# A change to a kernel

A Trainium2 kernel in raw Bass. Each change is traced through the code before it is run; then its result is given, and at the end why.

## The inputs

From the reference program:

~~~python
D_MODEL = 1024
BATCH = 1
SEQ = 1024
DEPTH = 2
DEC_BATCH = 8
DEC_SEQ = 4
PAST_LEN = 512
PAGE_SIZE = 128
N_A_LAYERS = DEPTH // 2
N_B_LAYERS = DEPTH - N_A_LAYERS
SSM_GROUP = 16
SSM_GROUPS = D_MODEL // SSM_GROUP
SSM_STATE = 64
DT_MIN = 0.001
DT_MAX = 0.1
N_HEADS = 8
HEAD_DIM = D_MODEL // (2 * N_HEADS)
V_DIM = 2 * HEAD_DIM
Q_DIM = N_HEADS * 2 * HEAD_DIM
KV_DIM = Q_DIM + N_HEADS * V_DIM
D_FF = 4 * D_MODEL
NUM_BUCKETS = 32
MAX_DISTANCE = 128
Q_BLOCK = 128
N_MOD = 6
ALPHA = (2.0 * DEPTH) ** 0.25
BETA = (8.0 * DEPTH) ** -0.25
LN_EPS = 1e-5
NEG_INF = -1e30
kernel_name = "yoco_s5_diffattn_decoder_step"
~~~

The reference program's inputs, by name, type and shape:

~~~text
x_prompt: float32 [1, 1024, 1024]
x_sample: float32 [8, 4, 1024]
state_ssm_re: float32 [1, 8, 64, 64]
state_ssm_im: float32 [1, 8, 64, 64]
cache_k: float32 [40, 128, 8, 2, 64]
cache_v: float32 [40, 128, 8, 128]
page_table: int32 [8, 4]
c_prompt: float32 [1, 1024]
c_sample: float32 [8, 1024]
rel_bias: float32 [32, 8]
w_ada: float32 [2, 1024, 6144]
b_ada: float32 [2, 6144]
ln_g: float32 [2, 2, 1024]
ln_b: float32 [2, 2, 1024]
ssm_lam_re: float32 [1, 64, 64]
ssm_lam_im: float32 [1, 64, 64]
ssm_log_dt: float32 [1, 64]
ssm_b_re: float32 [1, 64, 64, 16]
ssm_b_im: float32 [1, 64, 64, 16]
ssm_c_re: float32 [1, 64, 16, 64]
ssm_c_im: float32 [1, 64, 16, 64]
ssm_d: float32 [1, 1024]
ssm_w_glu_a: float32 [1, 1024, 1024]
ssm_w_glu_b: float32 [1, 1024, 1024]
w_ada_kv: float32 [1024, 2048]
b_ada_kv: float32 [2048]
w_kv: float32 [1024, 2048]
attn_w_q: float32 [1, 1024, 1024]
attn_lam: float32 [1, 4, 64]
attn_subln_g: float32 [1, 128]
attn_w_o: float32 [1, 1024, 1024]
mlp_w1: float32 [2, 1024, 4096]
mlp_w2: float32 [2, 4096, 1024]
~~~

## The kernel

This version passes the check below. Parts that the changes do not touch are left out, as marked.

~~~python
import math
from contextlib import ExitStack, contextmanager
import numpy as np
import concourse.bass as bass
from concourse import mybir
F32 = mybir.dt.float32
F32R = mybir.dt.float32r
I32 = mybir.dt.int32
ALU = mybir.AluOpType
ACT = mybir.ActivationFunctionType
AX = mybir.AxisListType
P = 128
D = 1024
KT = D // P
SEQ = 1024
NB, ST = 8, 4
NS = NB * ST
NT = SEQ + NS
NCH = 3
CH = NT // NCH
LASTP = SEQ - 2 * CH
NC9 = 1 + NB
G, GC, NP = 64, 16, 64
GB = P // GC
L = 8
NCK = SEQ // L
H, HD, VD = 8, 64, 128
DFF = 4096
PAGE = 128
PAST = 512
NPG = PAST // PAGE
NPHYS = 40
# ... lines 33 to 37 left out
WC = 256
FM = 1152
NPOW = L + 1
# ... lines 41 to 43 left out
class Chain:
    def __init__(self, eng, sem):
        self.eng, self.sem, self.n, self.base = eng, sem, 0, 0
    def __call__(self, ins):
        self.n += 1
        ins.then_inc(self.sem, 1)
        self.eng.wait_ge(self.sem, self.base + self.n)
    def turn(self, i, per_turn, before=0):
        self.base, self.n = i * per_turn + before, 0
@contextmanager
def semaphores(nc):
    taken = []
    def take(name):
        taken.append(nc.alloc_semaphore(name=name))
        return taken[-1]
    yield take
    nc.clear_and_free_semaphores(taken)
    nc.all_engine_barrier()
# ... lines 62 to 70 stand in the diff
    out[32] = (dist < 0)
    return out
def constants():
    ident = np.eye(P, dtype=np.float32)
    swap = np.roll(ident, P // 2, axis=1)
    flip = ident[::-1].copy()
    select = np.zeros((P, GB, L, GC), np.float32)
# ... lines 78 to 80 left out
    comb = np.zeros((H, 2, ST, H, ST), np.float32)
    for h in range(H):
# ... lines 83 to 88 left out
def params_block(nc, a, m):
    MAG = 12582912.0
    with ExitStack() as c:
        sb = lambda n, s, d=F32: c.enter_context(nc.sbuf_tensor(n, s, d, side="right"))
# ... lines 93 to 110 left out
        S = lambda n: signal(n)
# ... lines 112 to 114 left out
        blk = c.enter_context(nc.Block())
        n_tables = 0
        @blk.sync
        def _(sp):
            for out, src in ((lamr, a["ssm_lam_re"][0]), (lami, a["ssm_lam_im"][0]),
                             (logdt, a["ssm_log_dt"].rearrange("l (g o) -> (l g) o", o=1))):
                sp.dma_start(out[:], src).then_inc(small_in, 16)
# ... lines 122 to 133 left out
            for half, (x, y) in enumerate((("ssm_c_re", "ssm_c_im"), ("ssm_c_im", "ssm_c_re"))):
                dst = (crow, crowx)[half]
# ... lines 136 to 138 left out
            for half, (x, y) in enumerate((("state_ssm_re", "state_ssm_im"), ("state_ssm_im", "state_ssm_re"))):
                dst = (hrow, hrowx)[half]
# ... lines 141 to 145 left out
            for out, src in tables:
                sp.dma_start(out, src).then_inc(tables_in, 16)
# ... lines 148 to 153 left out
        def _(pool):
            for n, (dst, value) in enumerate(((m.ones[:], 1.0 / D), (m.onesv[:], 1.0 / VD), (eps[:], LN_EPS),
                                              (relx[32:33, :], NEG))):
                pool.memset(dst, value).then_inc(relx_set, 1)
                pool.wait_ge(relx_set, n + 1)
        @blk.scalar
        def _(act):
            act.wait_ge(angle_ready, 1)
            act.activation(tmp[:, 1, 0:NP], tmp[:, 0, 0:NP], ACT.Sin).then_inc(trig_done, 1)
            act.activation(tmp[:, 3, 0:NP], tmp[:, 2, 0:NP], ACT.Sin).then_inc(trig_done, 1)
            act.wait_ge(tables_in, 16 * n_tables)
            act.activation(csig[:], cond[:], ACT.Sigmoid).then_inc(silu_half, 1)
        @blk.vector
        def _(v):
# ... lines 168 to 266 left out
            def out(dst, src):
# ... lines 268 to 270 left out
                v.tensor_copy(dst, src).then_inc(turned_out, 1)
# ... lines 272 to 304 left out
        def _(pe):
# ... lines 306 to 315 left out
            pe.transpose(m.ps[:, 6, 0:112], brows1[:], m.ident[0:112, 0:112]).then_inc(turned, 1)
            pe.transpose(m.ps[:, 7, 0:65], brows2[:], m.ident[0:65, 0:65]).then_inc(turned, 1)
# ... lines 318 to 339 left out
def ada_block(nc, a, m):
    NSL = D // WC
    with ExitStack() as c:
        sb = lambda n, s, d=F32: c.enter_context(nc.sbuf_tensor(n, s, d, side="right"))
        wada = sb("wada", [P, 2 * NSL, KT, WC])
        signal = c.enter_context(semaphores(nc))
        S = lambda n: signal(n)
        landed = [S(f"a_landed{i}") for i in range(2 * NSL)]
        used, stored, dve_chain = S("a_used"), S("a_stored"), S("a_dve")
        spread_done, spread_out, rows_ready = S("a_spread"), S("a_spread_out"), S("a_rows")
        xs_in, xs_done, xs_out = S("a_xs_in"), S("a_xs_done"), S("a_xs_out")
# ... lines 351 to 365 stand in the diff
        @blk.tensor
        def _(pe):
            pe.sem_inc(used, 2 * NSL)
            for _, first, pairs in runs:
                with pe.Fori(0, pairs) as i:
                    for j in range(2):
                        pe.wait_ge(stored, (i + first) * 2 + j + 1)
                        for s in range(NSL):
                            slot = j * NSL + s
                            pe.wait_ge(landed[slot], (i + first + 1) * 16)
                            for mm in range(WC // P):
                                t = s * (WC // P) + mm
# ... lines 378 to 381 left out
                            q.then_inc(used, 1)
# ... lines 383 to 393 left out
        def _(v):
            ch = Chain(v, dve_chain)
            tt, ts = v.tensor_tensor, v.tensor_scalar
            v.sem_inc(stored, 2)
            for _, first, pairs in runs:
                with v.Fori(0, pairs) as i:
                    for j in range(2):
                        n = (i + first) * 2 + j
                        v.wait_ge(used, n * NSL + 3 * NSL)
# ... lines 403 to 436 left out
def ssm_block(nc, a, m):
    with ExitStack() as c:
        sb = lambda n, s, d=F32: c.enter_context(nc.sbuf_tensor(n, s, d, side="right"))
        signal = c.enter_context(semaphores(nc))
        S = lambda n: signal(n)
# ... lines 442 to 445 left out
        wt, v1, v2 = sb("wt", [P, GB, L, GC]), sb("v1", [P, GB, NPOW, GC]), sb("v2", [P, GB, L, GC])
# ... lines 447 to 451 left out
        pb, qb = sb("pb", [P, GB, NCK + 1]), sb("qb", [P, GB, NCK + 1])
# ... lines 453 to 464 left out
        blk = c.enter_context(nc.Block())
        @blk.sync
        def _(sp):
            xin = a["x_prompt"][0].rearrange("(c t) f -> c t f", t=L)
            sp.wait_ge(zero_ready, 5)
            with sp.Fori(0, KT) as i:
                cols = bass.ds(i * P, P)
                sp.wait_ge(g_turned, i + 1)
                sp.dma_start(xnat[:], xin[:, :, cols]).then_inc(x_in, 16)
                sp.dma_start(xsh[:, ST:L, :], a["s_xs"][:, :, cols]).then_inc(xs_in, 16)
# ... lines 475 to 480 left out
            for half, re in ((0, "re"), (1, "im")):
                cols = slice(half * NP, (half + 1) * NP)
                sp.dma_start(a[f"o_ssm_{re}_prompt"][0, 0], sout[:, 0, cols]).then_inc(st_out, 16)
                sp.dma_start(a[f"o_ssm_{re}_sample"][0].rearrange("b g p -> g b p"),
                             sout[:, 1:NC9, cols]).then_inc(st_out, 16)
            sp.wait_ge(st_out, 64)
        @blk.gpsimd
        def _(pool):
# ... lines 489 to 491 left out
            for n, (dst, value) in enumerate(zeros):
                pool.memset(dst, value).then_inc(zero_ready, 1)
                pool.wait_ge(zero_ready, n + 1)
            PER = 3 * NROT
            with pool.Fori(0, KT) as i:
# ... lines 497 to 509 left out
                pool.sem_inc(rot_ready, 1)
# ... lines 511 to 671 left out
class Stream:
    def __init__(self, nc, c, name):
        sb = lambda n, d=F32: c.enter_context(nc.sbuf_tensor(f"{name}_{n}", [P, 2, KT * WC], d))
        self.raw, self.hi, self.lo = sb("wraw"), sb("whi", F32R), sb("wlo", F32R)
    def sems(self, nc, c, name):
        signal = c.enter_context(semaphores(nc))
        S = lambda n: signal(f"{name}_{n}")
        self.landed = [S("landed0"), S("landed1")]
        self.hi_ready, self.lo_ready = S("hi_ready"), S("lo_ready")
    def load(self, sp, n, slot, src, parts=KT):
# ... lines 682 to 686 left out
    def cut_hi(self, act, slot, landed, done=None, count=None):
# ... lines 688 to 719 left out
def residual_block(nc, a, m):
    with ExitStack() as c:
        rows = c.enter_context(nc.sbuf_tensor("r_rows", [P, 2, D], F32, side="right"))
        signal = c.enter_context(semaphores(nc))
        S = lambda n: signal(n)
        landed, turned, copied = [S("r_landed0"), S("r_landed1")], S("r_turned"), S("r_copied")
        blk = c.enter_context(nc.Block())
# ... lines 727 to 729 left out
        def _(sp):
            for t, (src, n) in enumerate(tiles):
                if t >= 2:
                    sp.wait_ge(turned, t - 1)
                sp.dma_start(rows[0:n, t % 2, :], src).then_inc(landed[t % 2], 16)
        @blk.tensor
        def _(pe):
            for t, (_, n) in enumerate(tiles):
                pe.wait_ge(landed[t % 2], 16 * (t // 2 + 1))
                if t >= 4:
                    pe.wait_ge(copied, t - 3)
                for k in range(KT):
                    q = pe.transpose(m.ps[:, 2 * (t % 4) + k // 4, (k % 4) * P:(k % 4) * P + n],
                                     rows[0:n, t % 2, k * P:(k + 1) * P], m.ident[0:n, 0:n])
                q.then_inc(turned, 1)
        @blk.scalar
        def _(act):
            for t, (_, n) in enumerate(tiles):
                act.wait_ge(turned, t + 1)
                act.mul(m.x[:, :, t * P:t * P + n],
                        m.ps[:, 2 * (t % 4):2 * (t % 4) + 2, :].rearrange("p u (k q) -> p (u k) q", q=P)[:, :, 0:n],
                        ALPHA).then_inc(copied, 1)
def glu_block(nc, a, m, st):
    with ExitStack() as c:
        sb = lambda n, s, d=F32: c.enter_context(nc.sbuf_tensor(n, s, d, side="right"))
        signal = c.enter_context(semaphores(nc))
        S = lambda n: signal(n)
        sig, prod, tmp = sb("g_sig", [P, 2, CH]), sb("g_prod", [P, 2, CH]), sb("g_tmp", [P, NS])
        st.sems(nc, c, "g")
        pair_done, sig_ready, pair_out, chain = S("g_pair"), S("g_sig_ready"), S("g_out"), S("g_dve")
        blk = c.enter_context(nc.Block())
# ... lines 761 to 763 left out
        def _(sp):
            with sp.Fori(0, TURNS) as i:
                for j in range(2):
                    sp.wait_ge(st.hi_ready, i * 2 + j + 1)
                    sp.wait_ge(st.lo_ready, i * 2 + j + 1)
                    for dst, src in zip(halves(st.raw[:, j]), (a["ssm_w_glu_a"], a["ssm_w_glu_b"])):
                        sp.dma_start(dst, src[0].rearrange("(k p) n -> p k n", p=P)[:, :, bass.ds(i * WC + j * P, P)]
                                     ).then_inc(st.landed[j], 16)
        @blk.gpsimd
        def _(pool):
            st.start_lo(pool)
            with pool.Fori(0, TURNS) as i:
                for j in range(2):
                    st.cut_lo(pool, i * 2 + j, j)
# ... lines 778 to 794 left out
        def _(v):
            ch = Chain(v, chain)
            v.sem_inc(pair_out, 3)
            with v.Fori(0, TURNS) as i:
                ch.turn(i, 4)
                for p in range(PAIRS):
                    v.wait_ge(sig_ready, i * PAIRS + p + 1)
                    v.tensor_tensor(prod[:, p % 2], m.ps[:, 2 * (p % 3), 0:CH], sig[:, p % 2],
                                    ALU.mult).then_inc(pair_out, 1)
                    v.wait_ge(pair_out, i * PAIRS + p + 4)
                    gated_add(v, ch, m, prod[:, p % 2], 2, i * 2 + p // NCH, p % NCH, None, tmp[:])
            assert ch.n == 4, ch.n
# ... lines 807 to 819 left out
def norm_block(nc, a, m, n, name):
    last = n == 3
    with ExitStack() as c:
        sb = lambda nn, s, d=F32: c.enter_context(nc.sbuf_tensor(name + nn, s, d, side="right"))
        signal = c.enter_context(semaphores(nc))
        S = lambda nn: signal(name + nn)
        work, std, rstd = sb("work", [P, 2, KT, CH]), sb("std", [P, 2, CH]), sb("rstd", [P, 2, CH])
        mean_done, centred, squared, var_done = S("mean"), S("centred"), S("squared"), S("var")
        std_ready, scaled, h_ready, hi_ready, lo_ready, chain = (
            S("stdr"), S("scaled"), S("h"), S("hi"), S("lo"), S("dve"))
        blk = c.enter_context(nc.Block())
# ... lines 831 to 833 left out
        def _(pe):
            for i in range(NCH):
                for k in range(KT):
                    q = pe.matmul(bank(i, 0), m.ones[:], m.x[:, k, chunk(i)], start=(k == 0), stop=(k == KT - 1))
                q.then_inc(mean_done, 1)
            for i in range(NCH):
                pe.wait_ge(squared, i + 1)
                for k in range(KT):
                    q = pe.matmul(bank(i, 1), m.ones[:], work[:, i % 2, k, :], start=(k == 0), stop=(k == KT - 1))
                q.then_inc(var_done, 1)
# ... lines 844 to 872 left out
        def _(pool):
            if last:
                return
            for i in range(NCH):
                pool.wait_ge(hi_ready, i + 1)
                pool.tensor_tensor(m.hlo[:, :, chunk(i)], work[:, i % 2], m.hhi[:, :, chunk(i)].bitcast(F32),
                                   ALU.subtract).then_inc(lo_ready, 1)
            pool.wait_ge(lo_ready, NCH)
        @blk.vector
        def _(v):
# ... lines 883 to 887 left out
            for i in range(NCH):
# ... lines 889 to 896 left out
                else:
                    v.wait_ge(scaled, i + 1)
                    four = lambda x: x[:, n, :, 1:NC9].rearrange("p k (b o) -> p k b o", o=1).to_broadcast([P, KT, NB, ST])
                    dst = work[:, i % 2, :, LASTP:CH].rearrange("p k (b t) -> p k b t", t=ST)
# ... lines 901 to 907 left out
def remod_block(nc, a, m):
    with ExitStack() as c:
        work = c.enter_context(nc.sbuf_tensor("q_work", [P, 2, KT, CH], F32, side="right"))
        signal = c.enter_context(semaphores(nc))
        S = lambda n: signal("q_" + n)
        h_ready, s_ready, hi_ready, lo_ready, chain = S("h"), S("s"), S("hi"), S("lo"), S("dve")
        blk = c.enter_context(nc.Block())
# ... lines 915 to 929 left out
        def _(pool):
            for i in range(NCH):
                pool.wait_ge(hi_ready, i + 1)
                pool.tensor_tensor(m.hlo[:, :, chunk(i)], work[:, i % 2], m.hhi[:, :, chunk(i)].bitcast(F32),
                                   ALU.subtract).then_inc(lo_ready, 1)
        @blk.vector
        def _(v):
            ch = Chain(v, chain)
            v.wait_ge(lo_ready, 1)
            four = lambda x: x[:, 3, :, 1:NC9].rearrange("p k (b o) -> p k b o", o=1).to_broadcast([P, KT, NB, ST])
            dst = work[:, 0, :, LASTP:CH].rearrange("p k (b t) -> p k b t", t=ST)
            ch(v.tensor_tensor(dst, m.x[:, :, SEQ:NT].rearrange("p k (b t) -> p k b t", t=ST), four(m.cs), ALU.mult))
            v.tensor_tensor(dst, dst, four(m.cb), ALU.add).then_inc(s_ready, 1)
def mlp_block(nc, a, m, st, layer):
    name = f"m{layer}_"
    with ExitStack() as c:
        sb = lambda n, s, d=F32: c.enter_context(nc.sbuf_tensor(name + n, s, d, side="right"))
        signal = c.enter_context(semaphores(nc))
        S = lambda n: signal(name + n)
# ... lines 949 to 952 left out
        up_done, down_done, relu_ready, bank_free, hi_ready, hid_ready, chain = (
            S("up"), S("down"), S("relu_r"), S("free"), S("khi_r"), S("hid"), S("dve"))
        blk = c.enter_context(nc.Block())
# ... lines 956 to 959 left out
        def _(sp):
            with sp.Fori(0, TURNS) as e:
                for j in range(2):
                    st.load(sp, e * 4 + j, j, w1[:, :, bass.ds(e * (HK * P) + j * WC, WC)])
                for j in range(2):
                    st.load(sp, e * 4 + 2 + j, j, w2[:, bass.ds(e * HK, HK), j * 512:(j + 1) * 512], HK)
        @blk.gpsimd
        def _(pool):
# ... lines 968 to 973 left out
            def turn(e, last):
                st.cut_lo(pool, e * 4 + 1, 1)
                lows(e, range(UP // 2))
                st.cut_lo(pool, e * 4 + 2, 0)
                lows(e, range(UP // 2, UP))
                st.cut_lo(pool, e * 4 + 3, 1)
                if not last:
                    st.cut_lo(pool, e * 4 + 4, 0)
# ... lines 982 to 987 left out
        def _(act):
# ... lines 989 to 995 left out
            def turn(e, last):
                st.cut_hi(act, 1, e * 32 + 16, down_done, e * DOWN + DOWN)
                squares(e, range(UP // 2))
                st.cut_hi(act, 0, e * 32 + 32, up_done, e * UP + UP // 2)
                squares(e, range(UP // 2, UP))
                st.cut_hi(act, 1, e * 32 + 32, up_done, e * UP + UP)
                if not last:
                    st.cut_hi(act, 0, e * 32 + 48, down_done, e * DOWN + DOWN + DOWN // 2)
# ... lines 1004 to 1025 left out
        def _(pe):
            pe.sem_inc(down_done, DOWN)
            with pe.Fori(0, TURNS) as e:
                for g in range(UP):
# ... lines 1030 to 1033 left out
                    cols = slice((f % 2) * P, (f % 2 + 1) * P)
# ... lines 1035 to 1039 left out
                for g in range(DOWN):
# ... lines 1041 to 1044 left out
                    cols = slice((t % 4) * P, (t % 4 + 1) * P)
# ... lines 1046 to 1052 left out
def column_block(nc, a, m, st, name, w, gate=None, dst=None):
    with ExitStack() as c:
        sb = lambda n, s, d=F32: c.enter_context(nc.sbuf_tensor(name + n, s, d, side="right"))
        signal = c.enter_context(semaphores(nc))
        S = lambda n: signal(name + n)
        stage, tmp = sb("stage", [P, 2, NT]), sb("tmp", [P, NS])
        st.sems(nc, c, name)
        done, bank_free, stored, staged, chain = S("done"), S("free"), [S("stored0"), S("stored1")], S("staged"), S("dve")
        blk = c.enter_context(nc.Block())
# ... lines 1062 to 1065 left out
        def _(sp):
            with sp.Fori(0, TURNS) as i:
                for j in range(2):
                    st.load(sp, i * 2 + j, j, wv[:, :, bass.ds(i * (2 * WC) + j * WC, WC)])
        @blk.gpsimd
        def _(pool):
            st.start_lo(pool)
            with pool.Fori(0, TURNS) as i:
                for j in range(2):
                    st.cut_lo(pool, i * 2 + j, j)
        @blk.scalar
        def _(act):
            st.start_hi(act)
            for j in range(2):
                st.cut_hi(act, j, 16)
            if dst is not None:
                act.sem_inc(stored[0], 16)
                act.sem_inc(stored[1], 16)
            def turn(i, last):
                for j in range(2):
                    for t in range(2 * j, 2 * j + 2) if dst is not None else ():
                        act.wait_ge(staged, i * TPT + t + 1)
                        act.dma_start(dst[bass.ds(i * TPT + t, 1), :, :].rearrange("o p t -> (o p) t"),
                                      stage[:, t % 2]).then_inc(stored[t % 2], 16)
                    if not last:
                        st.cut_hi(act, j, i * 16 + 32, done, i * GR + (j + 1) * GR // 2)
            with act.Fori(0, TURNS - 1) as i:
                turn(i, False)
            turn(TURNS - 1, True)
            if dst is not None:
                for t in range(2):
                    act.wait_ge(stored[t], 16 + 16 * TURNS * TPT // 2)
# ... lines 1098 to 1116 left out
        def _(pe):
            with pe.Fori(0, TURNS) as i:
                for g in range(GR):
# ... lines 1120 to 1123 left out
                    cols = slice((t % 2) * P, (t % 2 + 1) * P)
# ... lines 1125 to 1129 left out
def kv_block(nc, a, m, st):
    name = "kv_"
    with ExitStack() as c:
        sb = lambda n, s, d=F32: c.enter_context(nc.sbuf_tensor(name + n, s, d, side="right"))
        signal = c.enter_context(semaphores(nc))
        S = lambda n: signal(name + n)
        TT = SEQ // P + 1
# ... lines 1137 to 1139 left out
        blk = c.enter_context(nc.Block())
# ... lines 1141 to 1145 left out
        def _(sp):
            with sp.Fori(0, 4) as i:
                for j in range(2):
                    st.load(sp, i * 2 + j, j, wv[:, :, bass.ds(i * (2 * WC) + j * WC, WC)])
        @blk.gpsimd
        def _(pool):
            st.start_lo(pool)
            with pool.Fori(0, 4) as i:
                for j in range(2):
                    st.cut_lo(pool, i * 2 + j, j)
        @blk.scalar
        def _(act):
# ... lines 1158 to 1162 left out
            def store(n, col, j, out):
                act.wait_ge(staged, n + 1)
                act.dma_start(out[0][:, :, bass.ds(col, WC)], stage[:, j, 0:TT - 1, :]).then_inc(stored[j], 16)
                act.dma_start(out[1][:, bass.ds(col, WC)], stage[P - NS:P, j, TT - 1, :]).then_inc(stored[j], 16)
            def turn(half, i, last):
                for j in range(2):
                    n = i + 2 * half
                    if not last:
                        st.cut_hi(act, j, n * 16 + 32, done, n * GR + (j + 1) * TT)
                    store(n * 2 + j, i * (2 * WC) + j * WC, j, outs[half])
# ... lines 1173 to 1179 left out
        def _(v):
            v.sem_inc(bank_free, 6)
            with v.Fori(0, 4) as i:
                for g in range(GR):
# ... lines 1184 to 1187 left out
                    v.tensor_copy(stage[:, j, t, :], m.ps[:, g % 6, 0:WC]).then_inc(bank_free, 1)
                    if t == TT - 1:
                        v.wait_ge(bank_free, i * GR + g + 7)
                        v.sem_inc(staged, 1)
        @blk.tensor
        def _(pe):
            with pe.Fori(0, 4) as i:
                for g in range(GR):
# ... lines 1196 to 1199 left out
                    first = t * P if t < TT - 1 else NT - P
# ... lines 1201 to 1205 left out
def rms_block(nc, a, m):
    with ExitStack() as c:
        sb = lambda n, s, d=F32: c.enter_context(nc.sbuf_tensor("n_" + n, s, d, side="right"))
        signal = c.enter_context(semaphores(nc))
        S = lambda n: signal("n_" + n)
        o, sq, std, out = sb("o", [P, 2, NT]), sb("sq", [P, 2, NT]), sb("std", [P, 2, NT]), sb("out", [P, 2, NT])
        gain = sb("gain", [P, 1])
        landed, squared, summed, std_ready, ready, hi_ready, lo_ready, chain = (
            [S("landed0"), S("landed1")], S("sq_r"), S("sum"), S("std_r"), S("ready"), S("hi"), S("lo"), S("dve"))
        x_in = S("x_in")
        blk = c.enter_context(nc.Block())
        @blk.sync
        def _(sp):
            sp.dma_start(m.x[:], a["s_x"]).then_inc(x_in, 16)
            for t in range(KT):
                if t >= 2:
                    sp.wait_ge(ready, t - 1)
                sp.dma_start(o[:, t % 2], a["s_o"][t]).then_inc(landed[t % 2], 16)
            sp.wait_ge(x_in, 16)
        @blk.scalar
        def _(act):
            for t in range(KT):
                act.wait_ge(landed[t % 2], 16 * (t // 2 + 1))
# ... lines 1229 to 1239 left out
        def _(pe):
            for t in range(KT):
                pe.wait_ge(squared, t + 1)
                if t >= 2:
                    pe.wait_ge(std_ready, t - 1)
                for n in range(NCH):
                    q = pe.matmul(m.ps[:, (t % 2) * 3 + n, 0:CH], m.onesv[:], sq[:, t % 2, chunk(n)], start=True, stop=True)
                q.then_inc(summed, 1)
        @blk.vector
        def _(v):
            ch = Chain(v, chain)
            ch(v.tensor_scalar(gain[:], m.lnt[:, 64:65], 1.0 - LAM_INIT, None, ALU.mult))
            for t in range(KT):
                v.wait_ge(std_ready, t + 1)
                v.wait_ge(landed[t % 2], 16 * (t // 2 + 1))
                ch(v.reciprocal(std[:, t % 2], std[:, t % 2]))
                if t >= 2:
                    v.wait_ge(lo_ready, t - 1)
                v.scalar_tensor_tensor(out[:, t % 2], o[:, t % 2], gain[:, 0:1], std[:, t % 2], ALU.mult,
                                       ALU.mult).then_inc(ready, 1)
        @blk.gpsimd
        def _(pool):
            for t in range(KT):
                pool.wait_ge(hi_ready, t + 1)
                pool.tensor_tensor(m.hlo[:, t], out[:, t % 2], m.hhi[:, t].bitcast(F32), ALU.subtract).then_inc(lo_ready, 1)
# ... lines 1265 to 1267 left out
        blk = c.enter_context(nc.Block())
        @blk.sync
        def _(sp):
            sp.dma_start(a["s_x"], m.x[:]).then_inc(saved, 16)
            sp.wait_ge(saved, 16)
def rows_out_block(nc, a, m):
    with ExitStack() as c:
        rows = c.enter_context(nc.sbuf_tensor("y_rows", [P, 2, D], F32, side="right"))
        signal = c.enter_context(semaphores(nc))
        S = lambda n: signal("y_" + n)
        turned, copied, stored = S("turned"), S("copied"), [S("stored0"), S("stored1")]
        blk = c.enter_context(nc.Block())
# ... lines 1280 to 1282 left out
        def _(pe):
            for t, (_, n) in enumerate(tiles):
                if t >= 4:
                    pe.wait_ge(copied, t - 3)
                for k in range(KT):
                    q = pe.transpose(m.ps[0:n, 2 * (t % 4) + k // 4, (k % 4) * P:(k % 4 + 1) * P],
                                     m.x[:, k, t * P:t * P + n], m.ident[:])
                q.then_inc(turned, 1)
        @blk.vector
        def _(v):
            for t, (_, n) in enumerate(tiles):
                v.wait_ge(turned, t + 1)
                if t >= 2:
                    v.wait_ge(stored[t % 2], 16 * (t // 2))
                v.tensor_copy(rows[0:n, t % 2], m.ps[0:n, 2 * (t % 4):2 * (t % 4) + 2, :].rearrange("p u q -> p (u q)")
                              ).then_inc(copied, 1)
        @blk.sync
        def _(sp):
            for t, (dst, n) in enumerate(tiles):
                sp.wait_ge(copied, t + 1)
                sp.dma_start(dst, rows[0:n, t % 2]).then_inc(stored[t % 2], 16)
            sp.wait_ge(stored[0], 16 * 5)
            sp.wait_ge(stored[1], 16 * 4)
def attention_block(nc, a, m):
    with ExitStack() as c:
        sb = lambda n, s, d=F32: c.enter_context(nc.sbuf_tensor("t_" + n, s, d, side="right"))
        signal = c.enter_context(semaphores(nc))
        S = lambda n: signal("t_" + n)
        QB = SEQ // P
        NK = PAST + NS
        R = 2 * NS
        SCALE = HD ** -0.5
        ptab = sb("ptab", [1, NB * NPG], I32)
        flip, comp = sb("flip", [P, P]), sb("comp", [R, 2])
        lamv, lamt, lams = sb("lamv", [P, 4 * HD]), sb("lamt", [P, HD]), sb("lams", [P, 2])
        neglam, rowlam = sb("neglam", [P, 1]), sb("rowlam", [R, 1])
        pastb, newb = sb("pastb", [R, PAST]), sb("newb", [R, 2 * NS - ST])
        newc, pause = sb("newc", [R, NS]), sb("pause", [P, 1])
        krows, kn, vn, qs = sb("krows", [NS, D]), sb("kn", [P, H, NS]), sb("vn", [P, D]), sb("qs", [P, H, NS])
        osam = sb("osam", [P, H, NS])
# ... lines 1323 to 1342 stand in the diff
        kview = a["o_k_prompt"][0].rearrange("(t p) h c d -> p t (h c d)", p=P)
        vview = a["o_v_prompt"][0].rearrange("(t p) h e -> p t (h e)", p=P)
        fd = a["s_dist"]
        once = [(flip[:], a["c_flip"]), (comp[:], a["c_comp"]),
                (lamv[:], a["attn_lam"][0].rearrange("a b -> (a b)").partition_broadcast(P)),
# ... lines 1348 to 1359 stand in the diff
            sp.wait_ge(zeroed, 3)
# ... lines 1361 to 1384 stand in the diff
                pool.memset(dst, value).then_inc(zeroed, 1)
                pool.wait_ge(zeroed, n + 1)
        @blk.scalar
# ... lines 1388 to 1394 stand in the diff
                act.wait_ge(s_soft, i + 1)
                act.activation(ls[:], ls[:], ACT.Exp, bias=smax[:, 2:3], accum_out=ssum[:, 0:1]).then_inc(s_exp, 1)
                act.wait_ge(kt_done, i + 1)
                act.copy(kt[:].rearrange("p (u q) -> p u q", q=512), m.ps[:, 0:2, :]).then_inc(kt_out, 1)
                def exps(q):
                    act.wait_ge(soft, i * QB + q + 1)
# ... lines 1401 to 1405 left out
                for q in range(QB):
                    if q + 1 < QB:
                        exps(q + 1)
# ... lines 1409 to 1430 stand in the diff
                    if h >= 4:
                        pe.wait_ge(ktp_v if h % 2 else ktp_a, i * (H // 2) + (h - 4) // 2 + 1)
                    for g in range(NPG):
                        q = pe.transpose(m.ps[:, h % 4, g * P:(g + 1) * P], kp[:, g, h * P:(h + 1) * P], m.ident[:])
                    q.then_inc(ktp_done, 1)
                pe.wait_ge(qbd_ready, i + 2)
                for h in range(H):
                    if h % 2 == 0:
                        pe.wait_ge(ktp_a, i * (H // 2) + h // 2 + 1)
                    else:
                        pe.wait_ge(ktp_v, i * (H // 2) + h // 2 + 1)
                    pe.matmul(m.ps[0:R, 4, :], flat[:, h * R:(h + 1) * R], ktp[:, h, :], start=(h == 0), stop=(h == H - 1))
                for h in range(H):
                    q = pe.matmul(m.ps[0:R, 5, 0:NS], flat[:, h * R:(h + 1) * R], kn[:, h, :], start=(h == 0), stop=(h == H - 1))
                q.then_inc(s_done, 1)
                pe.wait_ge(s_norm, i + 1)
                for g in range(NPG + 1):
                    n = P if g < NPG else NS
                    q = pe.matmul(m.ps[0:n, 6, g * NS:(g + 1) * NS], ls[:, g * P:g * P + n], m.comb[:], start=True, stop=True)
                q.then_inc(comb_done, 1)
                pe.wait_ge(comb_out, i + 1)
                pe.wait_ge(vp_in, i * (16 * NPG) + 16 * NPG)
                for h in range(H):
                    for g in range(NPG + 1):
                        v_ = vp[:, g, h * P:(h + 1) * P] if g < NPG else vn[:, h * P:(h + 1) * P]
# ... lines 1456 to 1467 stand in the diff
                        pe.wait_ge(kt_out, i + 1)
                        pe.wait_ge(bias_out, i + 1)
                    else:
                        pe.wait_ge(soft, i * QB + qb)
                    w = (qb + 1) * P
# ... lines 1473 to 1479 stand in the diff
                for qb in range(QB):
                    if qb + 1 < QB:
                        scores(qb + 1)
                    pe.wait_ge(w_ready, i * QB + qb + 1)
                    if qb == 0:
                        pe.wait_ge(pv_out, i + 1)
                    else:
                        pe.wait_ge(wt_out, i * QB + qb)
                    for t in range(qb + 1):
                        q = pe.transpose(m.ps[:, 4 + t // 4, (t % 4) * P:(t % 4 + 1) * P],
                                         lg[qb % 2][0][:, t * P:(t + 1) * P], m.ident[:])
                    q.then_inc(wt_done, 1)
                    pe.wait_ge(wt_out, i * QB + qb + 1)
# ... lines 1493 to 1500 stand in the diff
            tt, ts, stt = v.tensor_tensor, v.tensor_scalar, v.scalar_tensor_tensor
            v.sem_inc(o_out, QB)
            v.sem_inc(qbd_ready, 1)
            v.wait_ge(once_in, 16 * len(once))
            v.wait_ge(zeroed, 4)
            ts(pastb[:], pastb[:], 1.0 / SCALE, None, ALU.mult)
            ts(newb[:], newb[:], 1.0 / SCALE, None, ALU.mult)
            for k in range(2):
                pair = [lamv[:, (2 * k + j) * HD:(2 * k + j + 1) * HD] for j in range(2)]
                q = v.tensor_tensor_reduce(lamt[:], pair[0], pair[1], 1.0, 0.0, ALU.mult, ALU.add, lams[:, k:k + 1])
                ch(q)
            v.sem_inc(once_ready, 1)
# ... lines 1513 to 1519 left out
            with v.Fori(0, NB) as i:
                ch.turn(i, PER, before)
                tok = bass.ds(i * ST, ST)
                v.wait_ge(pv_done, i + 1)
                ts(qbd[0:HD, :, 0:ST], qs[0:HD, :, tok], 1.0, None, ALU.mult)
                ts(qbd[HD:P, :, ST:2 * ST], qs[HD:P, :, tok], 1.0, None, ALU.mult).then_inc(qbd_ready, 1)
                for h in range(1, H, 2):
                    v.wait_ge(ktp_done, i * H + H + h + 1)
# ... lines 1528 to 1542 left out
                v.tensor_copy(wtc[0:NS, NPG, :], m.ps[0:NS, 6, NPG * NS:(NPG + 1) * NS]).then_inc(comb_out, 1)
                v.wait_ge(pv_done, i + 2)
# ... lines 1545 to 1549 left out
                def logits(qb):
                    w, s = (qb + 1) * P, qb % 2
                    v.wait_ge(qk_done, i * QB + qb + 1)
                    if qb >= 2:
                        v.wait_ge(wt_done, i * QB + qb - 1)
                    v.memset(pause[:], 0.0)
                    for k in range(2):
                        src = m.ps[:, 2 * k:2 * k + 2, :].rearrange("p u q -> p (u q)")[:, 0:w]
# ... lines 1558 to 1562 left out
                for qb in range(QB):
                    if qb + 1 < QB:
                        logits(qb + 1)
                    w, s = (qb + 1) * P, qb % 2
                    v.wait_ge(exped, i * QB + qb + 1)
                    ch(v.reciprocal(rec[:, s, :], sums[:, s, :]))
                    ts(lg[s][0][:, 0:w], lg[s][0][:, 0:w], rec[:, s, 0:1], None, ALU.mult)
                    ch(ts(rec[:, s, 1:2], rec[:, s, 1:2], neglam[:, 0:1], None, ALU.mult))
                    stt(lg[s][0][:, 0:w], lg[s][1][:, 0:w], rec[:, s, 1:2], lg[s][0][:, 0:w], ALU.mult,
                        ALU.add).then_inc(w_ready, 1)
# ... lines 1573 to 1579 stand in the diff
        m.ps = c.enter_context(nc.psum_tensor("ps", [P, 8, 512], F32))
        m.ident, m.ones, m.onesv = sb("ident", [P, P]), sb("ones", [P, P]), sb("onesv", [P, P])
        m.eps = sb("eps", [P, 1])
        m.comb = sb("comb", [2 * NS, NS])
# ... lines 1584 to 1586 left out
        with ExitStack() as ch:
            with ExitStack() as c1:
# ... lines 1589 to 1593 left out
                m.h0s, m.h0x = sb1("h0s", [P, NB, G]), sb1("h0x", [P, NB, G])
                m.dskip, m.dskipd = sb1("dskip", [GC, G]), sb1("dskipd", [GC, G, GC])
                m.bat, m.sct = sb1("bat", [P, 112]), sb1("sct", [P, KT, NC9])
# ... lines 1597 to 1608 stand in the diff
            glu_block(nc, a, m, st)
            norm_block(nc, a, m, 0, "l0_")
# ... lines 1611 to 1618 stand in the diff
        attention_block(nc, a, m)
        with ExitStack() as ch:
            m.hhi, m.hlo = (ch.enter_context(nc.sbuf_tensor(n + "2", [P, KT, NT], F32R)) for n in ("hhi", "hlo"))
            m.x = ch.enter_context(nc.sbuf_tensor("x2", [P, KT, NT], F32))
# ... lines 1623 to 1639 left out
def kernel(**inputs):
# ... lines 1641 to 1649 left out
    for name, x in arrays.items():
        a[name[:-3]] = nc.dram_tensor(name, x.shape, mybir.dt.from_np(x.dtype), kind="ExternalInput").ap()
    for name, shape in _OUTS:
# ... lines 1653 to 1658 stand in the diff
~~~

## The check

Each version is built for the chip and then run in the instruction-level simulator with its race detector on. The run must end, and the outputs must be finite and agree with the reference within bounds. A version can fail by a data race, a semaphore race, a deadlock, NaN or inf, wrong values, a read of memory that it has not written, or a refusal by the build. The simulator fills memory that was never written with NaN and refuses most reads of bytes that still belong to an earlier tile.

## Change 1, to the kernel above

~~~diff
--- before.py
+++ after.py
@@ -62,9 +62,8 @@
 def bucket_onehot():
     dist = (D - 1) - np.arange(FM)
     n = np.maximum(dist, 0)
-    with np.errstate(divide="ignore"):
-        large = 16 + (np.log(np.maximum(n, 1).astype(np.float32) / np.float32(16))
-                      / np.float32(math.log(8.0)) * np.float32(16)).astype(np.int32)
+    large = 16 + (np.log(np.maximum(n, 1).astype(np.float32) / np.float32(16))
+                  / np.float32(math.log(8.0)) * np.float32(16)).astype(np.int32)
     b = np.where(n < 16, n, np.minimum(large, 31))
     out = np.zeros((33, FM), np.float32)
     out[b, np.arange(FM)] = (dist >= 0)
@@ -351,15 +350,20 @@
         sshift, sscale, xs = sb("sshift", [NB, D]), sb("sscale", [NB, D]), sb("xs", [NB, ST, D])
         blk = c.enter_context(nc.Block())
         runs = [(a["w_ada"][0], 0, 3), (a["w_ada"][1], 3, 3), (a["w_ada_kv"], 6, 1)]
+        def loads(queue, parity):
+            for src, first, pairs in runs:
+                view = src.rearrange("(k p) n -> p k n", p=P)
+                with queue.Fori(0, pairs) as i:
+                    for s in range(parity, 2 * NSL, 2):
+                        queue.wait_ge(used, (i + first) * (2 * NSL) + s + 1)
+                        queue.dma_start(wada[:, s], view[:, :, bass.ds(i * (2 * D) + s * WC, WC)]).then_inc(landed[s], 16)
+        @blk.scalar
+        def _(act):
+            loads(act, 1)
         @blk.sync
         def _(sp):
             sp.dma_start(xs[:], a["x_sample"]).then_inc(xs_in, 16)
-            for src, first, pairs in runs:
-                view = src.rearrange("(k p) n -> p k n", p=P)
-                with sp.Fori(0, pairs) as i:
-                    for s in range(2 * NSL):
-                        sp.wait_ge(used, (i + first) * (2 * NSL) + s + 1)
-                        sp.dma_start(wada[:, s], view[:, :, bass.ds(i * (2 * D) + s * WC, WC)]).then_inc(landed[s], 16)
+            loads(sp, 0)
             sp.wait_ge(xs_done, 1)
             sp.dma_start(a["s_xs"], xs[:]).then_inc(xs_out, 16)
             sp.wait_ge(xs_out, 16)
@@ -1323,20 +1327,20 @@
         kp, vp, ktp = sb("kp", [P, NPG, D]), sb("vp", [P, NPG, D]), sb("ktp", [P, H, PAST])
         qbd = sb("qbd", [P, H, 9 * 2 * ST])
         ls, smax, ssum, wtc = sb("ls", [R, NK]), sb("smax", [R, 3]), sb("ssum", [R, 2]), sb("wtc", [P, NPG + 1, NS])
-        qh, kr, vh, bd = sb("qh", [P, SEQ]), sb("kr", [P, QB, P]), sb("vh", [P, QB, P]), sb("bd", [P, SEQ])
+        qh, kr, vh, bd = sb("qh", [P, 2, SEQ]), sb("kr", [P, 2, QB, P]), sb("vh", [P, 2, QB, P]), sb("bd", [P, 2, SEQ])
         kt, bias, oh = sb("kt", [P, SEQ]), sb("bias", [P, SEQ]), sb("oh", [P, SEQ])
         lg = [[sb(f"lg{s}{k}", [P, SEQ]) for k in range(2)] for s in range(2)]
         wt = sb("wt", [P, QB, P])
         mx, nmx, sums, rec = sb("mx", [P, 2, 2]), sb("nmx", [P, 2, 2]), sb("sums", [P, 2, 2]), sb("rec", [P, 2, 2])
         once_in, pt_in, once_ready, lam_exp, kn_done = S("once_in"), S("pt_in"), S("once"), S("lam_exp"), S("kn_done")
-        kp_in, vp_in, head_in, out_done = S("kp_in"), S("vp_in"), S("head_in"), S("out")
+        kp_in, vp_in, head_in, out_done = S("kp_in"), S("vp_in"), [S("head_in0"), S("head_in1")], S("out")
         zeroed, qbd_ready, ktp_done, ktp_a, ktp_v = S("zeroed"), S("qbd"), S("ktp"), S("ktp_a"), S("ktp_v")
         s_done, s_soft, s_exp, s_norm, comb_done, comb_out, pv_done, pv_out = (
             S("s_done"), S("s_soft"), S("s_exp"), S("s_norm"), S("comb"), S("comb_out"), S("pv"), S("pv_out"))
         kt_done, kt_out, bias_done, bias_out = S("kt_done"), S("kt_out"), S("bias_done"), S("bias_out")
         qk_done, soft, exped, w_ready, wt_done, wt_out, o_done, o_out = (
             S("qk"), S("soft"), S("exped"), S("w"), S("wt_done"), S("wt_out"), S("o_done"), S("o_out"))
-        chain = S("dve")
+        osam_stored, chain = S("osam_stored"), S("dve")
         blk = c.enter_context(nc.Block())
         ck = a["cache_k"].rearrange("n p h c d -> n p (h c d)")
         cv = a["cache_v"].rearrange("n p h e -> n p (h e)")
@@ -1348,12 +1352,10 @@
                 (krows[:], a["o_k_sample"].rearrange("b t h c d -> (b t) (h c d)")),
                 (vn[0:NS, :], a["o_v_sample"].rearrange("b t h e -> (b t) (h e)")),
                 (qs[:], a["s_q"][:, :, SEQ:NT].rearrange("h p t -> p h t"))]
-        for k in range(2):
-            for t in range(ST):
-                for h in range(H):
-                    r = (h * 2 + k) * ST + t
-                    once.append((pastb[r:r + 1, :], fd[h:h + 1, D - 1 - PAST - t:D - 1 - t]))
-                    once.append((newb[r:r + 1, NS - ST:NS], fd[h:h + 1, D - 1 - t:D - 1 - t + ST]))
+        for r in range(2 * ST):
+            first = fd.offset + D - 1 - r % ST
+            once.append((pastb[r:R:2 * ST, :], bass.AP(fd.tensor, first - PAST, [[FM, H], [1, PAST]])))
+            once.append((newb[r:R:2 * ST, NS - ST:NS], bass.AP(fd.tensor, first, [[FM, H], [1, ST]])))
         @blk.sync
         def _(sp):
             sp.dma_start(ptab[:], a["page_table"].rearrange("(o b) g -> o (b g)", o=1)).then_inc(pt_in, 16)
@@ -1361,24 +1363,26 @@
             for dst, src in once:
                 sp.dma_start(dst, src).then_inc(once_in, 16)
             sp.wait_ge(pt_in, 16)
-            with sp.Fori(0, NB) as i:
-                pages = [sp.value_load(ptab[0:1, bass.ds(i * NPG + g, 1)], min_val=0, max_val=NPHYS - 1) for g in range(NPG)]
-                for buf, cache, sem, used in ((kp, ck, kp_in, ktp_done), (vp, cv, vp_in, pv_done)):
-                    sp.wait_ge(used, (i + 1) * H if used is ktp_done else i + 1)
-                    for g in range(NPG):
-                        sp.dma_start(buf[:, g, :], cache[bass.ds(pages[g], 1), :, :].rearrange("o p f -> (o p) f")
-                                     ).then_inc(sem, 16)
-                sp.wait_ge(o_done, i * QB + QB)
-                cols = bass.ds(i * P, P)
-                for dst, src in ((qh[:], a["s_q"][bass.ds(i, 1), :, 0:SEQ].rearrange("o p t -> (o p) t")),
-                                 (kr[:], kview[:, :, cols]), (vh[:], vview[:, :, cols]),
-                                 (bd[:], bass.AP(fd.tensor, fd.offset + i * FM, [[1, P], [1, SEQ]]))):
-                    sp.dma_start(dst, src).then_inc(head_in, 16)
-                sp.wait_ge(o_out, i * QB + 2 * QB)
-                sp.dma_start(a["s_o"][bass.ds(i, 1), :, 0:SEQ].rearrange("o p t -> (o p) t"), oh[:]).then_inc(out_done, 16)
+            with sp.Fori(0, NB // 2) as j:
+                for s in range(2):
+                    i = j * 2 + s
+                    pages = [sp.value_load(ptab[0:1, bass.ds(i * NPG + g, 1)], min_val=0, max_val=NPHYS - 1)
+                             for g in range(NPG)]
+                    for buf, cache, sem, used in ((kp, ck, kp_in, ktp_done), (vp, cv, vp_in, pv_done)):
+                        sp.wait_ge(used, (i + 1) * H if used is ktp_done else i + 1)
+                        for g in range(NPG):
+                            sp.dma_start(buf[:, g, :], cache[bass.ds(pages[g], 1), :, :].rearrange("o p f -> (o p) f")
+                                         ).then_inc(sem, 16)
+                    sp.wait_ge(o_done, i * QB + QB)
+                    cols = bass.ds(i * P, P)
+                    for dst, src in ((qh[:, s], a["s_q"][bass.ds(i, 1), :, 0:SEQ].rearrange("o p t -> (o p) t")),
+                                     (kr[:, s], kview[:, :, cols]), (vh[:, s], vview[:, :, cols]),
+                                     (bd[:, s], bass.AP(fd.tensor, fd.offset + i * FM, [[1, P], [1, SEQ]]))):
+                        sp.dma_start(dst, src).then_inc(head_in[s], 16)
             sp.wait_ge(pv_out, NB)
-            sp.dma_start(a["s_o"][:, :, SEQ:NT].rearrange("h p t -> p h t"), osam[:]).then_inc(out_done, 16)
-            sp.wait_ge(out_done, 16 * NB + 32)
+            sp.dma_start(a["s_o"][:, :, SEQ:NT].rearrange("h p t -> p h t"), osam[:]).then_inc(osam_stored, 16)
+            sp.wait_ge(osam_stored, 16)
+            sp.wait_ge(out_done, 16 * NB + 16)
         @blk.gpsimd
         def _(pool):
             for n, (dst, value) in enumerate(((newb[:], NEG), (vn[:], 0.0), (wtc[:], 0.0), (qbd[:], 0.0))):
@@ -1388,7 +1392,7 @@
         def _(act):
             act.wait_ge(once_ready, 1)
             act.activation(lams[:], lams[:], ACT.Exp).then_inc(lam_exp, 1)
-            with act.Fori(0, NB) as i:
+            def turn(i, s):
                 for h in range(0, H, 2):
                     act.wait_ge(ktp_done, i * H + H + h + 1)
                     act.copy(ktp[:, h, :], m.ps[:, h % 4, :]).then_inc(ktp_a, 1)
@@ -1409,22 +1413,27 @@
                     act.wait_ge(wt_done, i * QB + q + 1)
                     act.copy(wt[:].rearrange("p t q -> p (t q)")[:, 0:(q + 1) * P],
                              m.ps[:, 4:6, :].rearrange("p u q -> p (u q)")[:, 0:(q + 1) * P]).then_inc(wt_out, 1)
-                    act.wait_ge(o_done, i * QB + QB + q + 1)
+                    act.wait_ge(o_done, i * QB + 2 * QB + q + 1)
                     if q == 0:
                         act.wait_ge(out_done, i * 16 + 16)
                     act.copy(oh[:, q * P:(q + 1) * P], m.ps[:, 6 + q % 2, 0:P]).then_inc(o_out, 1)
+                act.wait_ge(o_out, i * QB + 2 * QB)
+                act.dma_start(a["s_o"][bass.ds(i, 1), :, 0:SEQ].rearrange("o p t -> (o p) t"), oh[:]).then_inc(out_done, 16)
+            with act.Fori(0, NB // 2) as j:
+                turn(j * 2, 0)
+                turn(j * 2 + 1, 1)
         @blk.tensor
         def _(pe):
             pe.sem_inc(ktp_done, H)
             pe.sem_inc(pv_done, 1)
-            pe.sem_inc(o_done, QB)
+            pe.sem_inc(o_done, 2 * QB)
             pe.sem_inc(out_done, 16)
             pe.wait_ge(once_in, 16 * len(once))
             for h in range(H):
                 q = pe.transpose(m.ps[:, 7, h * NS:(h + 1) * NS], krows[:, h * P:(h + 1) * P], m.ident[0:NS, 0:NS])
             q.then_inc(kn_done, 1)
             flat = qbd[:].rearrange("p h x -> p (h x)")
-            with pe.Fori(0, NB) as i:
+            def turn(i, s):
                 pe.wait_ge(kp_in, i * (16 * NPG) + 16 * NPG)
                 pe.wait_ge(o_out, i * QB + QB)
                 for h in range(H):
@@ -1456,12 +1465,12 @@
                         q = pe.matmul(m.ps[:, 7, h * ST:(h + 1) * ST], v_, wtc[:, g, h * ST:(h + 1) * ST],
                                       start=(g == 0), stop=(g == NPG))
                 q.then_inc(pv_done, 1)
-                pe.wait_ge(head_in, i * 64 + 64)
+                pe.wait_ge(head_in[s], (i - s) * 32 + 64)
                 for t in range(QB):
-                    q = pe.transpose(m.ps[:, t // 4, (t % 4) * P:(t % 4 + 1) * P], kr[:, t, :], m.ident[:])
+                    q = pe.transpose(m.ps[:, t // 4, (t % 4) * P:(t % 4 + 1) * P], kr[:, s, t, :], m.ident[:])
                 q.then_inc(kt_done, 1)
                 for u in range(2):
-                    q = pe.matmul(m.ps[:, 2 + u, :], flip[:], bd[:, u * 512:(u + 1) * 512], start=True, stop=True)
+                    q = pe.matmul(m.ps[:, 2 + u, :], flip[:], bd[:, s, u * 512:(u + 1) * 512], start=True, stop=True)
                 q.then_inc(bias_done, 1)
                 def scores(qb):
                     if qb == 0:
@@ -1473,7 +1482,7 @@
                     for k in range(2):
                         for u in range(0, w, 512):
                             n = min(512, w - u)
-                            q = pe.matmul(m.ps[:, 2 * k + u // 512, 0:n], qh[k * HD:(k + 1) * HD, qb * P:(qb + 1) * P],
+                            q = pe.matmul(m.ps[:, 2 * k + u // 512, 0:n], qh[k * HD:(k + 1) * HD, s, qb * P:(qb + 1) * P],
                                           kt[k * HD:(k + 1) * HD, u:u + n], start=True, stop=True)
                     q.then_inc(qk_done, 1)
                 scores(0)
@@ -1493,8 +1502,11 @@
                     if qb >= 2:
                         pe.wait_ge(o_out, i * QB + QB + qb - 1)
                     for t in range(qb + 1):
-                        q = pe.matmul(m.ps[:, 6 + qb % 2, 0:P], vh[:, t, :], wt[:, t, :], start=(t == 0), stop=(t == qb))
+                        q = pe.matmul(m.ps[:, 6 + qb % 2, 0:P], vh[:, s, t, :], wt[:, t, :], start=(t == 0), stop=(t == qb))
                     q.then_inc(o_done, 1)
+            with pe.Fori(0, NB // 2) as j:
+                turn(j * 2, 0)
+                turn(j * 2 + 1, 1)
         @blk.vector
         def _(v):
             ch = Chain(v, chain)
@@ -1573,7 +1585,7 @@
             assert ch.n == PER, ch.n
 class Mem:
     pass
-def program(nc, a, blocks=99):
+def program(nc, a):
     with ExitStack() as c:
         sb = lambda n, s, d=F32: c.enter_context(nc.sbuf_tensor(n, s, d))
         m = Mem()
@@ -1597,12 +1609,8 @@
                 m.spread = sb1("spread", [P, 2, G])
                 params_block(nc, a, m)
                 ada_block(nc, a, m)
-                if blocks < 1:
-                    return
                 m.hhi, m.hlo = (ch.enter_context(nc.sbuf_tensor(n, [P, KT, NT], F32R)) for n in ("hhi", "hlo"))
                 ssm_block(nc, a, m)
-            if blocks < 2:
-                return
             m.x = ch.enter_context(nc.sbuf_tensor("x", [P, KT, NT], F32))
             st = Stream(nc, ch, "first")
             residual_block(nc, a, m)
@@ -1611,8 +1619,6 @@
             mlp_block(nc, a, m, st, 0)
             norm_block(nc, a, m, 1, "l1_")
             kv_block(nc, a, m, st)
-            if blocks < 3:
-                return
             remod_block(nc, a, m)
             column_block(nc, a, m, st, "wq_", a["attn_w_q"][0], dst=a["s_q"])
             save_x_block(nc, a, m)
@@ -1653,6 +1659,6 @@
         a["o_" + name] = nc.dram_tensor("out_" + name, shape, F32, kind="ExternalOutput").ap()
     for name, shape in _SCRATCH:
         a[name] = nc.dram_tensor(name, shape, F32, kind="Internal").ap()
-    program(nc, a, 9)
+    program(nc, a)
     r = _run(nc, [arrays], core_ids=[0])
     return tuple(r.results[0]["out_" + name] for name, _ in _OUTS)
~~~

### Trace

1. The diff in order:
   - `bucket_onehot` loses `np.errstate`.
   - `ada_block` splits its `wada` loads by slot parity over the sync and scalar queues.
   - `qh`, `kr`, `vh`, `bd` gain a slot axis of 2. `head_in` becomes two semaphores, and `osam_stored` is new.
   - The `once` list fills `pastb` and `newb` with partition-strided DMAs.
   - The sync loop becomes 4 trips of two heads.
   - The head store `s_o` moves to the scalar queue, and `o_done` starts at `2 * QB`.
   - The scalar and tensor loops become `turn(i, s)`, called twice in 4 trips.
   - `blocks` and its early returns go.

2. Log. `np.maximum(n, 1)` keeps the argument at 1/16 or more, so no division warning and no infinity can arise. The values are the same.

3. Ada loads. NSL = 4, so there are 8 slots. The tensor engine does `pe.sem_inc(used, 2 * NSL)`, then one increment per slot in slot order.
   - Pair 0: slot s waits for s+1, at most 8, which the seed meets.
   - Pair 1: slot 1 waits for 10 = 8+2, so slots 0 and 1 of pair 0 have been consumed.
   - Pair 6 (first=6, i=0): slot 7 waits for 56 = 8+48, so all of pair 5 has been consumed.

   Can the two queues now confuse completion? Each slot has its own `landed[s]`, with one DMA of 16 per pair, and the reader waits for `(i + first + 1) * 16`. A slot's next DMA needs the `used` count that follows that wait, so no two DMAs in flight share a semaphore. The split does not rely on order between queues. The scalar engine ends without its own wait, but the last matmuls wait for every slot. Whether lines 383 to 393 hold another scalar body is not shown.

4. Space. The growth is 4 x 4096 = 16 KiB per partition. The attention tensors printed come to:
   - `kp`, `vp`, `ktp`: 49152
   - the doubled four: 32768
   - `kt`, `bias`, `oh`: 12288
   - `lg`: 16384
   - `wt`: 4096
   - `krows`, `vn`: 8192
   - `kn`, `qs`, `osam`: 3072
   - the rest: roughly 9.6 KB

   That is about 135.5 KB. `attention_block` stands outside the `ch` stack that held `x`, `hhi`, `hlo` and the stream. The usable space is about 208 KiB, so it fits far from the limit.

5. The `once` fills. The old row was `(h*2+k)*4+t` = 8h + (4k+t). The new r runs over 0..7 with t = r%4, and `pastb[r:R:2*ST, :]` gives rows r, r+8, ..., r+56, which is 8 rows in head order.
   - The source starts at D-1-t-512 with stride FM per head and 512 elements, which equals `fd[h, D-1-PAST-t:D-1-t]`.
   - For r=7, t=3: 1020-512 = 508 to 1019. This matches.
   - `newb` takes 4 elements from D-1-t, at most column 1026 for t=0, below 1152.

   Does the partition stride of 8 break a rule? The Trainium skill's DMA page says the DGE takes the partition from dim 0; here the stride is in dim 0 and later dims stay inside the row. The compute-engine rule of stepping one row does not govern this DMA. Waiters use `16 * len(once)`, so the shorter list carries through. `sp.wait_ge(zeroed, 3)` still orders the `newb` and `vn` memsets before the fills.

6. Head slots. The `o_done` seed is 16.
   - i=0 waits for 8 and i=1 for 16: both pass on the seed, one per empty slot.
   - i=2 waits for 24 = 16+8, so head 0 has finished all eight output groups.
   - i=7 waits for 64 = 16+48, so head 5, the former user of slot 1, has finished.

   Are `qh`, `kr`, `bd` also free then? Their readers are transposes and matmuls issued before the head's last output matmul. The TensorE page says matmuls complete in program order, so the last `o_done` increment covers them.

7. Head arrival. Each head adds 4 x 16 = 64 to `head_in[s]`. The wait `(i - s) * 32 + 64` gives 64 for heads 0 and 1, 128 for heads 2 and 3, and 256 for heads 6 and 7. The next group on a semaphore starts only after the head two earlier has finished, which includes its own `head_in` wait. No early partial count can meet a wait.

8. Prefetch exposed by dropping the sync queue's wait for `o_out`. Sync now reaches head i+1's pages while head i is still computing.
   - `kp`: the wait is `(i+1)*H`; for i=1, 16 = seed 8 + eight groups of head 0, so every read of `kp` is complete and `kp_in` for head 0 was fully awaited.
   - `vp`: `pv_done` at 2 = seed 1 + head 0, after `vp_in` was awaited and every `vp` read done.

   Single semaphores remain sound, because a batch starts only after the previous batch was awaited in full.

9. The scalar store. `act.copy` for group q waits for `o_done` at i*8+16+q+1. The seed of 16 plus 8i earlier groups makes that exactly group q of head i: head 0 needs 17..24, head 7 needs 73..80. The last value is 16+64 = 80.
   - The store waits for `o_out` at i*8+16: seed 8, plus 8(i+1). So head 0 needs 16, and the engine's own eight copies have finished before `oh` is read.
   - Overwriting `oh` at q=0 waits for `out_done` at i*16+16: head 0 uses the tensor engine's seed, and head 1 needs 32, which is the seed plus head 0's full store.

   Apart from the seeds, the `o_out` and `out_done` waits of the scalar engine need only increments already issued on its own queue, so no cycle forms. Issue from the scalar queue is hardware descriptor generation, which suits a plain copy.

10. Final stores. The `osam` store waits for `pv_out` at NB and now counts on `osam_stored`, so it cannot stand in for a head store in `out_done`. The sync engine waits for 16, and then for `out_done` at 144 = 16 + 8x16. The two kinds of store write disjoint columns, 0:SEQ and SEQ:NT.

11. PSUM and the tensor loop. `pe.wait_ge(o_out, i * QB + QB)` still stands at the opening of each turn, so banks of the previous head are drained as before. `kt_out`, `bias_out`, `soft` and `wt_out` keep counts in i, and i takes 0..7 in order as j*2 and j*2+1. The vector loop keeps 8 trips and the same counts. Operand slices such as `qh[k*HD:(k+1)*HD, s, ...]` start at partition 0 or 64 and keep a unit free step. `vh[:, s, t, :]` and `kr[:, s, t, :]` are [128,128]. In `scores`, no inner name s hides the slot.

12. Cycles. The tensor engine on head i needs `kp`, `vp` and head slots of i, issued by sync after events of head i-1 or i-2 only. Sync never waits on a later head, so progress holds. Sync holds eight page values per trip instead of four; the Trainium skill does not say what register limit applies, and nothing printed shows one.

13. The `blocks` argument was 9, so none of the shown returns fired and removing them changes nothing. Lines 1623 to 1639 are not shown and cannot be checked for the name.

14. Weighing: no fault was found. The riskiest new access is the slot reload of `qh`, `kr`, `vh`, `bd` during the neighbouring head. It is closed by `sp.wait_ge(o_done, i * QB + QB)` against the seed `pe.sem_inc(o_done, 2 * QB)`. The residual doubt lies in the strided `pastb` and `newb` destinations and the unseen lines. The forecast is that the version passes.

Verdict before the run: it passes the check (chance of passing: 88 in 100).

### Result

The version passed the check.

## Why change 1 passed

A near version failed with a semaphore race:

~~~text
SemaphoreRace: Activation (I-6751) waits for semaphore $107 t_out >= 128, which can be met by Activation (I-6706) (incremented it to 128) and also by SP (I-6559) (incremented it to 144): on hardware the wait may pass after either.
~~~

From that version to this one:

~~~diff
--- before.py
+++ after.py
@@ -351,13 +351,18 @@
         blk = c.enter_context(nc.Block())
         runs = [(a["w_ada"][0], 0, 3), (a["w_ada"][1], 3, 3), (a["w_ada_kv"], 6, 1)]
+        def loads(queue, parity):
+            for src, first, pairs in runs:
+                view = src.rearrange("(k p) n -> p k n", p=P)
+                with queue.Fori(0, pairs) as i:
+                    for s in range(parity, 2 * NSL, 2):
+                        queue.wait_ge(used, (i + first) * (2 * NSL) + s + 1)
+                        queue.dma_start(wada[:, s], view[:, :, bass.ds(i * (2 * D) + s * WC, WC)]).then_inc(landed[s], 16)
+        @blk.scalar
+        def _(act):
+            loads(act, 1)
         @blk.sync
         def _(sp):
             sp.dma_start(xs[:], a["x_sample"]).then_inc(xs_in, 16)
-            for src, first, pairs in runs:
-                view = src.rearrange("(k p) n -> p k n", p=P)
-                with sp.Fori(0, pairs) as i:
-                    for s in range(2 * NSL):
-                        sp.wait_ge(used, (i + first) * (2 * NSL) + s + 1)
-                        sp.dma_start(wada[:, s], view[:, :, bass.ds(i * (2 * D) + s * WC, WC)]).then_inc(landed[s], 16)
+            loads(sp, 0)
             sp.wait_ge(xs_done, 1)
             sp.dma_start(a["s_xs"], xs[:]).then_inc(xs_out, 16)
@@ -1336,5 +1341,5 @@
         qk_done, soft, exped, w_ready, wt_done, wt_out, o_done, o_out = (
             S("qk"), S("soft"), S("exped"), S("w"), S("wt_done"), S("wt_out"), S("o_done"), S("o_out"))
-        chain = S("dve")
+        osam_stored, chain = S("osam_stored"), S("dve")
         blk = c.enter_context(nc.Block())
         ck = a["cache_k"].rearrange("n p h c d -> n p (h c d)")
@@ -1376,6 +1381,7 @@
                         sp.dma_start(dst, src).then_inc(head_in[s], 16)
             sp.wait_ge(pv_out, NB)
-            sp.dma_start(a["s_o"][:, :, SEQ:NT].rearrange("h p t -> p h t"), osam[:]).then_inc(out_done, 16)
-            sp.wait_ge(out_done, 16 * NB + 32)
+            sp.dma_start(a["s_o"][:, :, SEQ:NT].rearrange("h p t -> p h t"), osam[:]).then_inc(osam_stored, 16)
+            sp.wait_ge(osam_stored, 16)
+            sp.wait_ge(out_done, 16 * NB + 16)
         @blk.gpsimd
         def _(pool):
~~~

The easiest break is `act.wait_ge(out_done, i * 16 + 16)`, which lets head i overwrite `oh`. At head 7 it needs 128: the tensor engine's seed of 16 plus seven head stores of 16. Any other increment of `out_done` must therefore be ordered after that wait or after the increments it counts.

In the near version sync's `osam` store also incremented `out_done`. Sync reaches it after `sp.wait_ge(pv_out, NB)`, with head 7's loads released by `o_done` at 64, head 5's last group. None of that orders it after head 6's store. The message says so: `t_out >= 128` can be met by Activation's I-6706 (likely head 6's store) or by SP's I-6559. Sync's 16 landing early gives 112 + 16 = 128 with head 6's store unfinished, and `oh` could be overwritten while being read; that order was not run.

Here `.then_inc(osam_stored, 16)` keeps sync's increment out, and the end waits for `osam_stored` at 16 and `out_done` at 16 * 8 + 16 = 144. The kernel before the change shared `out_done` safely: sync first waited for `o_out` at `i * QB + 2 * QB`, whose head 7 increments follow the scalar engine's last wait.

The message gives the rule. The DMA page agrees: two DMAs in flight on one semaphore can meet a wait meant for one of them.

On a chip. No chip run of this version is shown, and a pass in the simulator leaves that open.

The trace in hindsight. The forecast was right. Step 10 decided it: `osam` "cannot stand in for a head store in `out_done`". With step 9's per-head counts (16 for head 0, 32 for head 1) it closes the race the near version hit, though step 14 names the slot reload as riskiest. Recounted: `o_done` 24 and 64, `head_in` 64, 128 and 256, the final 144, and about 135.5 KB. The pass settles, for the build and simulator, the strided `pastb` and `newb` fills and the eight page values per trip. Step 3 left lines 383 to 393 open and step 13 lines 1623 to 1639.

To carry over. When stores move to another engine's queue, check every other DMA that increments the same semaphore: if the move leaves it ordered neither after a wait that does not count it nor after the increments that wait counts, the wait can race, and its own semaphore (as here) or a new wait that orders it is a cure.
